# Gated convolution and linear recurrence mixer, then squared-ReLU MLP, fp32

A Trainium2 kernel in Tile, and a series of changes to it. Each change is traced through the code, then its result is given.

The kernel takes 2048 tokens in four blocks of 512, two blocks per pass of the outer loop. Each fp32 product of the projections and the MLP is three float32r matmuls over a high and a low part, and the MLP forms its blocks from seven products in the order `ORDER`. Sums of weight blocks for the second pair are prepared by a generator that `step()` advances between products, and are kept in DRAM through `put`. Temporaries share 27 slots of tag `t`, split operands 15 slots of tag `w`, and PSUM four tiles of two banks. Tile adds the waits that the tile accesses need, and `tc.issue_after(made_at["sp"])` queues the generator's DMAs behind the DMA last noted there, such as a spill or refill.

## The inputs

The reference program's inputs, by name, type and shape:

~~~text
x: float32 [1, 2048, 1024]
norm_mix_g: float32 [1, 1024]
w_in: float32 [1, 1024, 3584]
conv_w: float32 [1, 3, 512]
rnn_conv_w: float32 [1, 4, 1024]
rnn_conv_b: float32 [1, 1024]
w_a: float32 [1, 16, 64, 64]
b_a: float32 [1, 1024]
w_x: float32 [1, 16, 64, 64]
b_x: float32 [1, 1024]
lru_lambda: float32 [1, 1024]
g_norm_conv: float32 [1, 512]
g_norm_rnn: float32 [1, 1024]
w_out: float32 [1, 1536, 1024]
norm_mlp_g: float32 [1, 1024]
w_mlp_in: float32 [1, 1024, 4096]
w_mlp_out: float32 [1, 4096, 1024]
final_norm_g: float32 [1024]
~~~

## The kernel

This version passes the check below. Parts that the changes do not touch are left out, as marked.

~~~python
from contextlib import ExitStack
from itertools import chain
import concourse.bass as bass
import concourse.tile as tile
from concourse import mybir
from concourse._compat import with_exitstack
from concourse.masks import make_identity
F32 = mybir.dt.float32
F32R = mybir.dt.float32r
AF = mybir.ActivationFunctionType
ALU = mybir.AluOpType
MUL, ADD, SUB, MAX = ALU.mult, ALU.add, ALU.subtract, ALU.max
P = 128
SEQ = 2048
D = 1024
KD = D // P
TB = 512
NB = SEQ // TB
NT = TB // P
NLRU = 8
NCONV = 4
COL_B, COL_C, COL_V, COL_X, COL_G = 0, 512, 1024, 1536, 2560
DFF = 4096
NS = DFF // 512
EPS = 1e-6
TSLOTS = 27
WSLOTS = 15
WARM = 6
AHEAD = 2
OUT_AHEAD = 2
# ... lines 31 to 33 left out
IN_AHEAD = 3
SOONER = 200
PERIOD = 4
BG_FROM = 14
BG_UNITS = 24
BG_STEPS = 2
ORDER = (1, 2, 6, 5, 7, 3, 4)
def KEEP(u, n):
    return 3 <= u < n + 3
ROWS = [
# ... lines 44 to 69 left out
):
    nc = tc.nc
    V = nc.vector
# ... lines 73 to 78 left out
    cp = ctx.enter_context(tc.tile_pool(name="cp", bufs=1))
    hp = ctx.enter_context(tc.tile_pool(name="hp", bufs=2))
    tp = ctx.enter_context(tc.tile_pool(name="tp", bufs=TSLOTS))
    wp = ctx.enter_context(tc.tile_pool(name="wp", bufs=WSLOTS))
    xp = ctx.enter_context(tc.tile_pool(name="xp", bufs=3))
    sp = ctx.enter_context(tc.tile_pool(name="sp", bufs=4))
    rp = ctx.enter_context(tc.tile_pool(name="rp", bufs=1))
    dp = ctx.enter_context(
        tc.tile_pool(name="dp", bufs=2, space=bass.MemoryType.DRAM)
    )
    psp = ctx.enter_context(
        tc.tile_pool(name="psp", bufs=4, space=bass.MemoryType.PSUM)
    )
    elsewhere = set()
    def temp(name, shape=(P, 2, TB), dt=F32):
        if name in elsewhere:
            return wp.tile(list(shape), dt, tag="w", name=name)
        return tp.tile(list(shape), dt, tag="t", name=name)
    def wtile(name, shape, dt=F32):
        return wp.tile(list(shape), dt, tag="w", name=name)
    def psum(name, shape=(P, 2, TB)):
        return psp.tile(list(shape), F32, tag="ps", name=name)
    def wide(name, extra):
        return xp.tile([P, 2, TB + extra], F32, tag="x", name=name)
    def small(name):
        return sp.tile([P, NT], F32, tag=name, name=name)
    def src_col(w, col):
        v = w[:, col : col + 256].rearrange("(k p) c -> p k c", p=P)
        return [v[:, 0:4, :], v[:, 4:8, :]], (P, 4, 256)
# ... lines 108 to 116 left out
    PAIRED = 2
    UNITS = ("x0", "g0", "x1", "c0", "g1", "x2", "v0", "g2", "x3", "b0", "g3", "c1", "v1", "b1")
    COLS = dict(x=COL_X, g=COL_G, c=COL_C, v=COL_V, b=COL_B)
# ... lines 120 to 128 left out
    NU = len(UNITS) + 6
    cache = {}
    def put_by(u, tiles):
        cache[units[u][0]] = []
        for part in tiles:
            row = []
            for t in part:
                d = dp.tile(list(t.shape), F32, name="d_w")
# ... lines 137 to 141 left out
    cursor = [0]
    def load_tiles(srcs, shape, name, new):
        tiles = []
        for s in srcs:
# ... lines 146 to 148 left out
        return tiles
    def split_into(hi, lo, src, lo_engine=None):
        nc.scalar.copy(hi, src)
        return (lo_engine or V).tensor_tensor(lo, src, hi.bitcast(F32), SUB).ins
# ... lines 153 to 181 left out
    def take(nm, ahead=AHEAD, lo_engine=None):
# ... lines 183 to 191 left out
        if KEEP(u, NU):
            put_by(u, splits[u])
        return splits.pop(u)
    def passes(s, m):
        return [(s[0], m[0]), (s[0], m[1]), (s[1], m[0])]
    def mm_cols(ps, w, h, j, lo=0, hi=TB, ks=range(KD)):
        for k in ks:
            pl = passes(w, h)
            for i, (ws, hs) in enumerate(pl):
                nc.tensor.matmul(
                    ps[:, j, lo:hi],
                    ws[k // 4][:, k % 4, j * P : (j + 1) * P],
                    hs[:, k, lo:hi],
                    start=k == 0 and i == 0,
                    stop=k == KD - 1 and i == len(pl) - 1,
                )
    made = {}
    def col_unit(nm, h, ahead=AHEAD):
        if nm in made:
            return made.pop(nm)
        w = take(nm, ahead)
        if BG_UNITS <= cursor[0] < BG_UNITS + 9:
            for _ in range(BG_STEPS):
                step()
        ps = psum("ps_" + nm[0])
        for ks in (range(4), range(4, KD)):
            for j in range(2):
                mm_cols(ps, w, h, j, ks=ks)
        return ps
    def mm_rows(ps, y, w, j, t, first, final):
        pl = passes(y, w)
        for i, (ys, ws) in enumerate(pl):
            for half in range(2):
                nc.tensor.matmul(
# ... lines 226 to 228 left out
                    start=first and i == 0,
                    stop=final and i == len(pl) - 1,
                )
    ident = cp.tile([P, P], F32, name="ident")
# ... lines 233 to 235 left out
    ones_r = cp.tile([P, P], F32R, name="ones_r")
# ... lines 237 to 262 left out
    def x_half(b, t, dh):
        return xt[b, t // 2, dh][:, t % 2, :]
    def gain(src):
        g = temp("gain", (P, D))
        nc.sync.dma_start(g, src[None, :].broadcast_to([P, D]))
# ... lines 268 to 279 left out
    def keep_gates():
        for t in gates[:2]:
            d = dp.tile([P, NLRU, P], F32, name="d_gate")
# ... lines 283 to 294 left out
    prm = cp.tile([P, nrows], F32, name="prm")
# ... lines 296 to 311 left out
    warm = cp.tile([P, 1], F32, name="warm")
# ... lines 313 to 334 left out
    HALF = [slice(0, 512), slice(512, D)]
# ... lines 336 to 368 left out
    def diagonal_act(rs, n):
        hi = temp("diag_hi", (P, n, P), F32R)
        lo = temp("diag_lo", (P, n, P), F32R)
        for k in range(n):
            f = rs[:, k : k + 1]
            nc.scalar.activation(hi[:, k, :], ident, AF.Copy, scale=f)
            V.scalar_tensor_tensor(lo[:, k, :], ident, f, hi[:, k, :].bitcast(F32), MUL, SUB)
        return hi, lo
    def spread(diag, n, ps=None):
        if ps is None:
            ps = psum("bc", (P, n * P))
        for i, d in enumerate(diag):
            nc.tensor.matmul(
                ps, ones_r, d.rearrange("p n q -> p (n q)"), start=i == 0, stop=i == 1
            )
        return ps
# ... lines 385 to 389 left out
    def new_h():
        return (
            hp.tile([P, KD, TB], F32R, tag="h", name="h_hi"),
            hp.tile([P, KD, TB], F32R, tag="h", name="h_lo"),
# ... lines 394 to 480 left out
    sp4 = cp.tile(L8, F32, name="sp4")
    sp8 = cp.tile(L8, F32, name="sp8")
    l_neg = cp.tile(L8, F32, name="l_neg")
    l_u = cp.tile(L8, F32, name="l_u")
    def softplus_begin():
        l_abs = cp.tile(L8, F32, name="l_abs")
# ... lines 487 to 489 left out
    def softplus_end():
        l_d, l_w, l_w2, l_s = (cp.tile(L8, F32, name="l_" + n) for n in ("d", "w", "w2", "s"))
# ... lines 492 to 504 left out
    halo = cp.tile([P, NLRU, 3], F32, name="halo")
    haloc = cp.tile([P, NCONV, 2], F32, name="haloc")
    state = cp.tile([P, NLRU, 1], F32, name="state")
# ... lines 508 to 677 left out
    def spill(nm, t):
        d = dp.tile(list(t.shape), F32, name="d_" + nm)
        made_at["sp"] = nc.sync.dma_start(d, t).ins
        return d
    def refill(nm, d):
        t = temp(nm, tuple(d.shape))
        made_at["sp"] = nc.sync.dma_start(t, d).ins
        return t
    def split_new(src, new, nm, lo_engine=None):
        shape = list(src.shape)
        hi = new(nm + "_hi", shape, F32R)
# ... lines 689 to 691 left out
    class Up:
        def __init__(self, s, by_act=False):
            self.s = s
            self.by_act = by_act
            self.ready = {}
            self.t = {}
        def load(self, fs=range(2)):
            v = w1[:, 512 * self.s : 512 * self.s + 512].rearrange(
                "(h k p) (f c) -> f h p k c", p=P, h=2, f=2
            )
            for f in fs:
                pair = []
                for h in range(2):
                    r = wtile("w1", (P, 4, 256))
                    nc.sync.dma_start(r, v[f, h])
                    pair.append(r)
                if f == 0:
                    self.a11, self.a12 = pair
                else:
                    self.a21, self.a22 = pair
        def sums(self, i):
            tt = V.tensor_tensor
            if i == 6:
                self.s3 = wtile("s3", (P, 4, 256))
                tt(self.s3, self.a11, self.a21, SUB)
                tt(self.a21, self.a21, self.a22, ADD)
                self.s2 = self.a11
                tt(self.s2, self.a21, self.a11, SUB)
            if i == 3:
                tt(self.a12, self.a12, self.s2, SUB)
        def prepare(self, i):
            src = {1: "a11", 2: "a12", 6: "s2", 5: "a21", 7: "s3", 3: "a12", 4: "a22"}[i]
            self.ready[i] = split_new(getattr(self, src), wtile, "w")
        def multiply(self, i, H):
            w = self.ready.pop(i)
            if i in (1, 2, 5):
                ps = psum("up")
                if i == 1:
                    self.x = ps
                elif i == 2:
                    self.y = ps
                else:
                    self.w = ps
            elif i == 3:
                ps = self.w
            else:
                ps = self.x
            pl = passes(w, H[i])
            for j in range(2):
                for k in range(4):
                    for n, (ws, hs) in enumerate(pl):
                        nc.tensor.matmul(
                            ps[:, j, :],
                            ws[:, k, j * P : (j + 1) * P],
                            hs(k),
                            start=i in (1, 2, 5) and k == 0 and n == 0,
                            stop=k == 3 and n == len(pl) - 1,
                            skip_group_check=i not in (1, 2, 5),
                        )
# ... lines 751 to 755 left out
            def square(t):
                if self.s < 3 or self.by_act:
                    nc.scalar.activation(t, t, AF.Relu)
                    nc.scalar.activation(t, t, AF.Square)
                else:
                    V.scalar_tensor_tensor(t, t, 0.0, t, MAX, MUL)
# ... lines 762 to 797 left out
    class Down:
# ... lines 799 to 804 left out
        def load(self, a, home=None):
            r0 = 1024 * self.s + 512 * a
            v = w2[r0 : r0 + 512, :].rearrange(
                "(f j p) (e n) -> f e p j n", p=P, f=2, e=2
            )
            order = ((11, (0, 0)), (21, (1, 0)), (12, (0, 1)), (22, (1, 1)))
            for n, (nm, (f, e)) in enumerate(order):
                t = temp("w2") if home is None else home[:, n]
                nc.sync.dma_start(t, v[f, e])
                self.b[a, nm] = t
        def fetch(self, i, a, Z):
            self.z[i, a] = refill("z", Z[2 * self.s + a, i])
        def sums(self, a):
            tt = V.tensor_tensor
            b11, b12, b21, b22 = (self.b[a, n] for n in (11, 12, 21, 22))
            t3 = temp("t3")
            tt(t3, b22, b12, SUB)
            tt(b12, b12, b11, SUB)
            t2 = temp("t2")
            tt(t2, b22, b12, SUB)
            self.t.update({(1, a): b11, (2, a): b21, (3, a): b22, (5, a): b12, (6, a): t2, (7, a): t3})
        def last_sum(self, a):
            V.tensor_tensor(self.b[a, 21], self.b[a, 21], self.t[6, a], SUB)
            self.t[4, a] = self.b[a, 21]
        def prepare(self, i, a):
            z = split_new(self.z.pop((i, a)), wtile, "z")
            self.ready[i, a] = (z, split_new(self.t[i, a] if (i, a) in self.t else self.b[a, {1: 11, 2: 21}[i]], wtile, "w"))
        def multiply(self, i, a):
            z, w = self.ready.pop((i, a))
            if a == 0 and i in (1, 2, 5):
                ps = [psum("dn") for _ in range(2)]
                if i == 1:
                    self.x = ps
                elif i == 2:
                    self.y = ps
                else:
                    self.w = ps
            ps = {2: "y", 5: "w", 3: "w"}.get(i, "x")
            ps = getattr(self, ps)
            pl = passes(z, w)
            for t in range(NT):
                for p in range(2):
                    for n, (zs, ws) in enumerate(pl):
                        nc.tensor.matmul(
                            ps[t // 2][:, t % 2, :],
                            zs[:, p, t * P : (t + 1) * P],
                            ws[:, p, :],
                            start=i in (1, 2, 5) and a == 0 and p == 0 and n == 0,
                            stop=a == 1 and p == 1 and n == len(pl) - 1,
                            skip_group_check=i not in (1, 2, 5),
                        )
        def multiply_last(self, after):
            pl = []
            for a in range(2):
                z, w = self.ready.pop((4, a))
                pl.append(passes(z, w))
            for t in (0, 2, 1, 3):
                for a in range(2):
                    for p in range(2):
                        for n, (zs, ws) in enumerate(pl[a]):
                            nc.tensor.matmul(
                                self.x[t // 2][:, t % 2, :],
                                zs[:, p, t * P : (t + 1) * P],
                                ws[:, p, :],
                                start=False,
                                stop=a == 1 and p == 1 and n == 2,
                                skip_group_check=True,
                            )
                after(t, self.x[t // 2][:, t % 2, :])
        def drain(self, i, b):
            def add(b, dh, ps):
                for th in range(2):
                    V.tensor_add(xt[b, th, dh], ps[th], xt[b, th, dh])
# ... lines 878 to 891 left out
    class Finish:
# ... lines 893 to 896 left out
        def square(self, t, dh, junk):
            nc.scalar.activation(
                junk, x_half(self.b, t, dh), AF.Square, accum_out=self.ss[dh][:, t : t + 1]
            )
        def first(self):
# ... lines 902 to 907 left out
            V.tensor_scalar(self.ss[self.dh], self.ss[self.dh], 1.0 / D, EPS, MUL, ADD)
        def add(self, t, ps):
            dh = 1 - self.dh
            if ps is not None:
                V.tensor_add(x_half(self.b, t, dh), ps, x_half(self.b, t, dh))
            self.square(t, dh, self.junk[:, dh])
        def factors(self, t0, n):
            dh = 1 - self.dh
            tt = slice(t0, t0 + n)
# ... lines 917 to 935 left out
            V.tensor_mul(rs, s, q)
        def rows(self, t0, n):
            dh = 1 - self.dh
            for t in range(t0, t0 + n):
# ... lines 940 to 947 left out
        def tiles(self, other):
            held = []
            def end(t):
                self.factors(t, 1)
                self.rows(t, 1)
            def take_tile(t, ps):
                self.add(t, ps)
                if t == 0:
                    other.factors(0, NT)
                if t in (0, 2):
                    other.rows(t, 2)
                if held:
                    end(held.pop())
                held.append(t)
                if t == NT - 1:
                    end(held.pop())
            return take_tile
    bcs = [cp.tile([P, TB], F32, name="bcs%d" % i) for i in range(2)]
# ... lines 966 to 999 left out
    def mixers(b, h, early=None):
# ... lines 1001 to 1053 left out
        y1 = split_y(ysB[1], "g_norm_rnn", 2)
        ysA[1], accA = conv_b(1, h, accA, u)
        return ysA, [yB, y1] + ysB[2:], accA, accB
    def conv_stats(acc):
        fold(acc)
        return stats(acc, 512, "A")
    HALVES = {
        "x0": ("x0", "x1"), "x1": ("x2", "x3"), "g0": ("g0", "g1"), "g1": ("g2", "g3"),
        "c": ("c0", "c1"), "v": ("v0", "v1"), "b": ("b0", "b1"),
    }
    PORDER = ("x0", "g0", "x1", "g1", "c", "v", "b")
    sums_of = {}
    in_mlp = []
    def prepare_sums():
        tt = V.tensor_tensor
        W = [P, 4, 256]
        def load(nm, f, k):
            t = xp.tile(W, F32, tag="x", name="w_in") if in_mlp else temp("w_in", W)
            unit = HALVES[nm][f]
            nc.sync.dma_start(t, src_col(w_in, COLS[unit[0]] + 256 * int(unit[1]))[0][k])
            return t
        def split(src):
            hi = temp("sum_hi", W, F32R)
            split_into(hi, src.bitcast(F32R), src)
            return hi
        def put(nm, i, hi, src):
            row = []
            for t in (hi.bitcast(F32), src):
                d = dp.tile(W, F32, name="d_sum")
                nc.sync.dma_start(d, t)
                row.append(d)
            sums_of[nm, i] = row
        for nm in PORDER:
            a11, a21 = load(nm, 0, 0), load(nm, 1, 0)
            yield
            a22 = load(nm, 1, 1)
            yield
            s3 = temp("s3", W)
            tt(s3, a11, a21, SUB)
            tt(a21, a21, a22, ADD)
            yield
            tt(a11, a21, a11, SUB)
            hi = split(s3)
            yield
            put(nm, 7, hi, s3)
            a12 = load(nm, 0, 1)
            hi = split(a21)
            yield
            put(nm, 5, hi, a21)
            tt(a12, a12, a11, SUB)
            yield
            hi = split(a11)
            yield
            put(nm, 6, hi, a11)
            hi = split(a12)
            yield
            put(nm, 3, hi, a12)
            yield
    OUT_ROWS = (("oB0", "oB1", "oA0"), ("oB2", "oB3", "oA1"))
    out_sums = {}
    def prepare_out_sums():
        tt = V.tensor_tensor
        W = [P, 2, TB]
        def load(g, kh, dh):
            t = xp.tile(W, F32, tag="x", name="w_out") if in_mlp else temp("w_out", W)
            nm = OUT_ROWS[kh][g]
            row = 256 * int(nm[2]) + (512 if nm[1] == "B" else 0)
            v = w_out[row : row + 256, :].rearrange("(j p) n -> p j n", p=P)
            nc.sync.dma_start(t, v[:, :, 512 * dh : 512 * dh + 512])
            return t
        def split(src):
            hi = temp("sum_hi", W, F32R)
            split_into(hi, src.bitcast(F32R), src)
            return hi
        def put(i, g, hi, src):
            row = []
            for t in (hi.bitcast(F32), src):
                d = dp.tile(W, F32, name="d_sum")
                nc.sync.dma_start(d, t)
                row.append(d)
            out_sums[i, g] = row
        for g in range(3):
            b12, b11 = load(g, 0, 1), load(g, 0, 0)
            yield
            b22 = load(g, 1, 1)
            yield
            t3 = temp("t3", W)
            tt(t3, b22, b12, SUB)
            tt(b12, b12, b11, SUB)
            yield
            tt(b22, b22, b12, SUB)
            hi = split(t3)
            yield
            put(7, g, hi, t3)
            b21 = load(g, 1, 0)
            hi = split(b12)
            yield
            put(5, g, hi, b12)
            tt(b21, b21, b22, SUB)
            hi = split(b22)
            yield
            put(6, g, hi, b22)
            hi = split(b21)
            yield
            put(4, g, hi, b21)
    def step():
        with tc.issue_after(made_at["sp"]):
            steps[0] += next(background, 0) is None
    class In(Up):
        def load(self, i):
            if (self.s, i) in sums_of:
                ds = sums_of[self.s, i]
            else:
                f, k = {1: (0, 0), 2: (0, 1), 4: (1, 1)}[i]
                ds = [part[k] for part in cache[HALVES[self.s][f]]]
            row = []
            for d, nm in zip(ds, ("w_hi", "w_lo")):
                t = wtile(nm, (P, 4, 256), F32R)
                nc.sync.dma_start(t.bitcast(F32), d)
                row.append(t)
            self.ready[i] = tuple(row)
    LAST = (6, 7, 4, 5, 3)
    def mixers2(b, H, rest, st):
# ... lines 1177 to 1189 left out
        todo = {}
        def at(n, fn, *args):
            todo.setdefault(min(n, len(seq) - 1), []).append((fn, *args))
        def square(y, q):
            return nc.scalar.activation(q, y, AF.Square).ins
        def add_rows(acc, n, q):
            if not acc:
                acc.append(temp("acc"))
# ... lines 1198 to 1205 left out
        def spill_y(y):
            d = dp.tile(list(y.shape), F32, name="d_y")
            nc.scalar.dma_start(d, y)
            return d
        class Chain:
            def __init__(self, pr, n):
                self.key, self.c0 = (pr, n), 2 * pr
            def conv(self, j):
# ... lines 1214 to 1219 left out
                for k in range(1, 4):
                    stt(o, src[:, j, k : k + TB], par("rnn_conv_w", 8 * k + c), o, MUL, ADD)
            def split(self):
                self.hl = lru_split(self.xr)
            def gates(self, j):
# ... lines 1225 to 1276 left out
            def out(self):
# ... lines 1278 to 1284 left out
                yB[n][pr] = spill_y(s)
            def add(self):
                add_rows(accB, self.key[1], v_of.pop(self.key))
        chains = [Chain(m // 2, m % 2) for m in range(8)]
        for at_n in range(PERIOD, PERIOD * 11):
            m, phase = divmod(at_n, PERIOD)
            def put(m, name, *args):
                if 0 <= m < len(chains):
                    at(at_n, getattr(chains[m], name), *args)
# ... lines 1294 to 1306 left out
        for m, ch in enumerate(chains):
            first = {0: 4, 1: 8, 2: 9}.get(m, PERIOD * m)
            for j in range(2):
# ... lines 1310 to 1312 left out
                pieces.insert(names.index("gates") if "gates" in names else 0, (ch.conv, j))
        def gelu(key):
            nc.scalar.activation(s_of[key], s_of[key], AF.Gelu_apprx_tanh)
        for n, key in ((4, (0, 0)), (14, (0, 1)), (14, (1, 1)), (27, (2, 0)), (30, (2, 1)), (30, (3, 1))):
            at(n, gelu, key)
        def with_halo(t, hal, c0, n):
            m = hal.shape[2]
            nc.gpsimd.tensor_copy(t[:, :, 0:m], hal[:, c0 : c0 + 2, :])
            nc.gpsimd.tensor_copy(hal[:, c0 : c0 + 2, :], t[:, :, TB : TB + m])
        def new(kind, pr, n):
            if kind == "x":
                t = x_in[pr, n] = wide("xr_in", 3)
                return t[:, :, 3:]
            if kind == "g":
                t = s_of[pr, n] = temp("s")
            elif kind == "c":
                if (pr, n) == (0, 0):
                    t = gc[pr, n] = wide("gc_x", 0)
                else:
                    t = gc[pr, n] = temp("gc" if n else "gc0")
            elif kind == "v":
                t = x_in[pr, n] = wide("cv", 2)
                return t[:, :, 2:]
            else:
                t = temp("bq")
            return t
        def complete(at_n, kind, k, f, n, t, ps):
# ... lines 1340 to 1356 left out
            elif kind == "v":
                g = gc.pop((pr, n))
                if t is None:
                    t = new(kind, pr, n)
                    V.tensor_mul(t, ps, g)
                else:
                    V.tensor_mul(t, t, g)
                for key in keys:
                    cv = x_in.pop(key)
                    with_halo(cv, haloc, 2 * pr, n)
                    def taps(key=key, cv=cv):
                        us[key] = conv_taps(2 * pr, cv)
                    todo.setdefault(at_n, []).append((taps,))
            else:
                u = us.pop((pr, n))
                if t is None:
                    t = new(kind, pr, n)
                    V.tensor_mul(u, ps, u)
                else:
                    V.tensor_mul(u, t, u)
                square(u, t)
                yA[n][pr] = u
                at(at_n + 1, add_rows, accA, n, t)
        def drain(at_n, p, kind, k, i):
            part = {1: (0, 0), 2: (0, 0), 6: (0, 1), 3: (0, 1), 5: (1, 1), 7: (1, 1)}
            held = (1, 6, 7 if kind in "vb" else 5)
            if i == 4:
                complete(at_n, kind, k, 1, 0, None, p.x)
                return
            f, n = part[i]
            ps = p.y if i == 2 else p.w if i in (5, 3) else p.x
            if i in held:
                p.t[f, n] = new(kind, 2 * k + f, n)
                nc.scalar.copy(p.t[f, n], ps)
            else:
                t = p.t[f, n]
                V.tensor_add(t, ps, t)
                complete(at_n, kind, k, f, n, t, None)
        for n in range(-IN_AHEAD, len(seq)):
            m = n + IN_AHEAD
            if m < len(seq):
                ins[seq[m][0]].load(seq[m][1])
            if n < 0:
                continue
            nm, i = seq[n]
            k = int(nm[1]) if nm[0] in "xg" else 0
            p = ins[nm]
            p.multiply(i, H)
            drain(n, p, nm[0], k, i)
            for fn, *args in todo.pop(n, ()):
                fn(*args)
            rest(n)
            for fn, *args in todo.pop(n, ()):
                fn(*args)
    def w_out_rows(b, ysB, accB, during):
        po = [psum("po") for _ in range(NT)]
        held = []
        for pr in range(4):
            w = take("oB%d" % pr, ahead=1 if pr == 1 else OUT_AHEAD)
            y = ysB[pr]
            if pr < 2:
# ... lines 1418 to 1420 left out
            for t in range(NT):
                if pr < 2 and t == 3:
                    held.append((y, w))
                    continue
                for j in range(2):
                    mm_rows(po[t], y, w, j, t, pr == 0 and j == 0, pr == 3 and j == 1)
            if pr == 0 and b + 1 == PAIRED:
                next_part(b + 2, 8, po[3][:, 1, :])
            if pr == 1:
# ... lines 1430 to 1447 left out
    def w_out_conv(b, ysA, rA, ahead, after, held=1, between=None):
# ... lines 1449 to 1455 left out
        for t in range(NT):
            po = psum("po")
            for pr in range(2):
                for j in range(2):
# ... lines 1460 to 1465 left out
            n_xs, root = norm_tile(b, t, gmlp)
            xs.append(n_xs)
            if t % 2:
                for dh in range(2):
                    keep_x[b, t // 2, dh] = spill("x2", xt[b, t // 2, dh])
            if t and t - 1 < NT - held:
                with tc.issue_after(root):
                    after(t - 1, xs[t - 1])
        return xs
    background = chain(prepare_sums(), prepare_out_sums())
    steps = [0]
    keep_x = {}
    H = {}
    hs = {}
    def operand(i, tiles):
        H[i] = tuple((lambda k, n=n: tiles[n][k // 2][:, k % 2, :]) for n in range(2))
        return tiles
    def new_operand(i):
        return operand(i, [[temp("H%d" % i, dt=F32R) for _ in range(2)] for _ in range(2)])
    def split_pair(i, srcs):
        t = new_operand(i)
        for q in range(2):
            split_into(t[0][q], t[1][q], srcs[q])
    def first_operands():
        r = []
        for i in (1, 2):
            w = hp.tile([P, 2, 4, TB], F32R, tag="h", name="H%d" % i)
            operand(i, [[w[:, n, 2 * q : 2 * q + 2] for q in range(2)] for n in range(2)])
            r.append(w)
        return r
    def split_first(ws, n, src):
        i, q = n // 2, n % 2
        ks = slice(2 * q, 2 * q + 2)
# ... lines 1499 to 1502 left out
    def later_operands(n, r0, r1, t2):
        if n == 4:
            for q in range(2):
                V.tensor_tensor(r1[q], r1[2 + q], r1[q], SUB)
            split_pair(7, r1[:2])
        if n == 5:
            split_pair(3, r1[2:])
        if n == 6:
            for q in range(2):
                V.tensor_tensor(r0[2 + q], r0[2 + q], t2[q], SUB)
            split_pair(4, r0[2:])
    def rows(name, n):
        return rp.tile([P, n], F32, tag=name, name=name)
    def stats_of(acc, n, ps):
        for t in range(NT):
            nc.tensor.matmul(
                ps[:, t : t + 1],
                acc[:, n, t * P : (t + 1) * P],
                ones[:, 0:1],
                start=True,
                stop=True,
            )
    def rstd_rows(ps, channels, nm):
        n = ps.shape[1]
        a, s, q, r = (rows(k + nm, n) for k in "asqr")
        V.tensor_scalar(a, ps, 1.0 / channels, EPS, MUL, ADD)
        nc.scalar.activation(s, a, AF.Sqrt)
        V.reciprocal(s, s)
        V.tensor_mul(q, s, s)
        V.tensor_mul(q, q, a)
        V.tensor_scalar(q, q, -0.5, 1.5, MUL, ADD)
        V.tensor_mul(r, s, q)
        return r, a
    class WOut:
# ... lines 1537 to 1539 left out
        def load(self, i, g):
            row = []
            for n in range(2):
                t = wtile("w_o", (P, 2, TB), F32R)
                if i > 3:
                    nc.sync.dma_start(t.bitcast(F32), out_sums[i, g][n])
                else:
                    parts = cache[OUT_ROWS[i > 1][g]][n]
                    c = 512 * (i == 3)
                    for j in range(2):
                        nc.sync.dma_start(t[:, j].bitcast(F32), parts[j][:, 0, c : c + 512])
                row.append(t)
            self.w[i, g] = row
        def split(self, i, g, src):
            hi, lo = temp("y_hi", dt=F32R), temp("y_lo", dt=F32R)
            split_into(hi, lo, src)
            self.y[i, g] = hi, lo
        def multiply(self, i, t, ps, gs, first, final):
            n = 0
            for g in gs:
                for j in range(2):
                    for k, (ys, ws) in enumerate(passes(self.y[i, g], self.w[i, g])):
                        n += 1
                        nc.tensor.matmul(
                            ps[t // 2][:, t % 2, :],
                            ys[:, j, t * P : (t + 1) * P],
                            ws[:, j, :],
                            start=first and n == 1,
                            stop=final and n == 6 * len(gs),
                            skip_group_check=True,
                        )
        def add(self, i, t, ps, rB):
            n, dh = {1: (0, 0), 2: (0, 0), 6: (0, 1), 5: (1, 1), 3: (0, 1), 7: (1, 1), 4: (1, 0)}[i]
            xv = x_half(self.b + n, t, dh)
            c = n * NT + t
            V.scalar_tensor_tensor(xv, ps[t // 2][:, t % 2, :], rB[:, c : c + 1], xv, MUL, ADD)
    def load_x_half(b, dh):
        for th in range(2):
            r = temp("x")
            r0 = b * TB + th * 256
            nc.sync.dma_start(
                r,
                x[r0 : r0 + 256, dh * 512 : dh * 512 + 512].rearrange("(t p) d -> p t d", p=P),
            )
            xt[b, th, dh] = r
# ... lines 1585 to 1588 left out
    def pair_before_mlp(b, ups):
# ... lines 1590 to 1596 left out
        def load(n):
            for i, g in todo[:n]:
                o.load(i, g)
            del todo[:n]
        def rest(n):
# ... lines 1602 to 1607 left out
            if n == 39:
                for k in range(2):
                    raws_y = hp.tile([P, 4, 2, TB], F32, tag="h", name="y_raw")
# ... lines 1611 to 1618 left out
            if n == 42:
                ps = psum("sps", (P, 2 * NT))
                for k in range(2):
                    stats_of(st["accB"][0], k, ps[:, k * NT : k * NT + NT])
                st["rB"], st["aB"] = rstd_rows(ps, D, "B")
                sums(0, wtile)
            if n == 43:
                for g in B:
                    o.split(2, g, y[0, 1, g])
                load(1)
            if n == 44:
                load(1)
            if n == 46:
                Y[1] = psum("wo_y")
                quotient(0)
                load(1)
            if n == 47:
                load(1)
            if n == 48:
                spread(st["diag"], NT, Y[1][:, 1, :])
        B = (0, 1)
        Y = [None, None]
        s1 = {}
        def fetch(k, prs):
            for pr in prs:
                nc.sync.dma_start(y[k, pr // 2, pr % 2], st["yB"][k][pr])
        def quotient(k):
            ps = Y[1][:, 0, :NT]
            stats_of(st["accA"][0], k, ps)
            q, _ = rstd_rows(ps, 512, "A%d" % k)
            cols = slice(k * NT, k * NT + NT)
            V.tensor_mul(q, q, st["rB"][:, cols])
            V.tensor_mul(q, q, st["aB"][:, cols])
            st["diag"] = diagonal_act(q, NT)
        def sums(g, new):
            s1[g] = new("s1", (P, 2, TB))
            tt(s1[g], y[1, 0, g], y[1, 1, g], ADD)
            tt(y[1, 0, g], y[0, 0, g], y[1, 0, g], SUB)
        def second_sum(g):
            tt(y[0, 0, g], s1[g], y[0, 0, g], SUB)
        def fourth_sum(g):
            tt(y[0, 1, g], y[0, 1, g], y[0, 0, g], SUB)
        def scale(n, k, row):
            t = y[n, k, 2]
            for j in range(2):
                V.scalar_tensor_tensor(
                    t[:, j, :], t[:, j, :], par("g_norm_conv", 2 * k + j), row, MUL, MUL
                )
        mixers2(b, H, rest, st)
        elsewhere.clear()
        rB = st["rB"]
        for n in range(2):
            for k in range(2):
                y[n, k, 2] = st["yA"][n][k]
        X = [psum("wo_x") for _ in range(2)]
        load(2)
        for k in range(2):
            scale(0, k, Y[1][:, 1, :])
            o.split(1 + k, 2, y[0, k, 2])
        for t in range(NT):
            o.multiply(1, t, X, B, True, False)
        load_x_half(b, 0)
        quotient(1)
        sums(1, temp)
        for t0 in (0, 2):
            for t in (t0, t0 + 1):
                o.multiply(1, t, X, (2,), False, True)
            if t0 == 0:
                second_sum(0)
            for t in (t0, t0 + 1):
                o.add(1, t, X, rB)
        second_sum(1)
        Y[0] = psum("wo_y")
        o.multiply(2, 0, Y, range(3), True, True)
        spread(st["diag"], NT, Y[1][:, 1, :])
        load(3)
        for g in B:
            o.split(6, g, y[0, 0, g])
        o.multiply(2, 1, Y, range(3), True, True)
        for k in range(2):
            scale(1, k, Y[1][:, 1, :])
        for t in range(2):
            o.add(2, t, Y, rB)
        sums(2, temp)
        second_sum(2)
        o.split(6, 2, y[0, 0, 2])
        for t in (2, 3):
            o.multiply(2, t, Y, range(3), True, True)
        for t in (2, 3):
            o.add(2, t, Y, rB)
        load_x_half(b, 1)
        load_x_half(b + 1, 1)
        TORDER = (0, 2, 1, 3)
        def product(i, ps, first, behind):
            for n, t in enumerate(TORDER):
                o.multiply(i, t, ps, range(3), first, True)
                o.add(i, t, ps, rB)
                behind(n, t)
        def prepare(i, src, n):
            if n == 0:
                load(3)
            if n < 3:
                o.split(i, n, src[n])
        def of(n, k):
            return [y[n, k, g] for g in range(3)]
# ... lines 1724 to 1728 left out
        Y = [psum("wo_w") for _ in range(2)]
# ... lines 1730 to 1774 left out
    def mlp(b, ups, r0, r1, t2, rest, xs, turns_at, prepared):
        Z = {}
# ... lines 1777 to 1781 left out
        for n in range(-LEAD1, len(seq)):
# ... lines 1783 to 1786 left out
            if 0 <= m < len(seq):
                ups[seq[m][0]].sums(seq[m][1])
            if n == -LEAD1:
                ups[1].load((0,))
                ups[0].load((1,))
            if n < 0:
                continue
            s, i = seq[n]
            ups[s].multiply(i, H)
            if s == NS - 1 and i in (3, 4):
                downs[0].prepare(1, i - 3)
            ups[s].drain(i, Z)
            if n == 0:
                ups[2].load((0,))
            for t in turns_at.get(n, ()):
                rest(t, xs[t])
            if n == 4:
                ups[1].load((1,))
            later_operands(n, r0, r1, t2)
            if b < PAIRED and BG_FROM <= n < len(seq) - 9 and i != 3:
                step()
                if i == 2:
                    step()
            if i == 3 and s == 0:
                ups[2].load((1,))
            if i == 5 and s >= 2 and s + 1 < NS:
                ups[s + 1].load()
            if s == NS - 1:
                if i in (1, 2):
                    if i == 2:
                        downs[0].fetch(1, 0, Z)
                        downs[0].fetch(1, 1, Z)
                    downs[0].load(i - 1, hp.tile([P, 4, 2, 512], F32, tag="h", name="w2_first"))
                if i == 6:
                    downs[0].fetch(2, 0, Z)
                    downs[0].fetch(2, 1, Z)
                if i == 5:
                    downs[0].sums(0)
                if i == 7:
                    downs[0].sums(1)
                    downs[0].fetch(6, 0, Z)
                if i == 3:
                    for th in range(2):
                        xt[b, th, 0] = refill("x2", keep_x[b, th, 0])
        more = b + 2 < NB
        seq = [(s, i, a) for s in range(NS // 2) for i in ORDER for a in range(2)]
        fetched = 5
        for n in range(-LEAD2, len(seq)):
            m = n + LEAD2
            if m < len(seq):
                s, i, a = seq[m]
                if m > 1:
                    downs[s].prepare(i, a)
                if i == 1 and s:
                    downs[s].sums(a)
                if i == 2:
                    downs[s].last_sum(a)
            for at, bb, dh in ((1, b, 1), (3, b + 1, 1), (9, b + 1, 0)):
                if n == at:
                    for th in range(2):
                        xt[bb, th, dh] = refill("x2", keep_x[bb, th, dh])
            if n < 0:
                continue
            while fetched < min(n + LEAD2 + 3, len(seq)):
                s, i, a = seq[fetched]
                downs[s].fetch(i, a, Z)
                fetched += 1
            s, i, a = seq[n]
            end = s == NS // 2 - 1
            if not (end and i == 4):
                downs[s].multiply(i, a)
                if a == 1:
                    downs[s].drain(i, b)
            elif a == 1:
                downs[s].multiply_last(ends[1].tiles(ends[0]))
            if i == 7 and s + 1 < NS // 2:
                downs[s + 1].load(a)
            if more and n > 6 and (s < NS // 2 - 1 or i in (1, 2)):
                step()
            if more and s == NS // 2 - 1:
                if (i, a) == (6, 1):
                    load_xt(b + 2)
                    hw = first_operands()
                if i in (7, 3):
# ... lines 1871 to 1893 left out
    for b in range(0, NB, 2):
        ups = [Up(s, b < PAIRED) for s in range(NS)]
        if b < PAIRED:
# ... lines 1897 to 1904 left out
            raw0 = [temp("raw0") for _ in range(4)]
            xs = w_out_conv(b, ysA, conv_stats(accA), 2, lambda t, xs: turn(xs, t, raw0))
            h = nxt["h"]
            h0 = []
            keep_gates()
            def early():
                turn(xs[-1], NT - 1, raw0)
                h0.extend(spill("h0", r) for r in raw0)
            ysA, ysB, accA, accB = mixers(b + 1, h, early)
            r0 = []
            hw = []
            def during(pr):
                if pr == 0:
                    r0.extend(refill("h0", d) for d in h0)
                    hw.extend(first_operands())
                split_first(hw, pr, r0[pr])
                if pr == 3:
                    ups[0].load((0,))
            w_out_rows(b + 1, ysB, accB, during)
            rA = conv_stats(accA)
            r1, t2, rest = turns(r0)
            with tc.manual_schedule(engines={nc.tensor.engine}):
                xs = w_out_conv(b + 1, ysA, rA, 1, rest, 2)
                mlp(b, ups, r0, r1, t2, rest, xs, {0: (2,), 1: (3,)}, 0)
        else:
# ... lines 1930 to 1936 left out
_INS = ["x", "w_in", "w_out", "norm_mlp_g", "w_mlp_in", "w_mlp_out", "final_norm_g",
        "x_t", "rows_t", "gate_w"]
_OUTS = [((1, 2048, 1024), "float32")]
def kernel(**inputs):
    import numpy as _np
    import concourse.bacc as _bacc
    import concourse.tile as _tile
# ... lines 1944 to 1963 left out
    for name in _INS:
# ... lines 1965 to 1967 left out
        args.append(nc.dram_tensor(f"in_{name}_dram", a.shape, _mybir.dt.from_np(a.dtype), kind="ExternalInput").ap())
    for i, (shape, dtype) in enumerate(_OUTS):
        dt = _mybir.dt.from_np(_np.dtype(dtype))
        args.append(nc.dram_tensor(f"out_{i}_dram", shape, dt, kind="ExternalOutput").ap())
# ... lines 1972 to 1976 left out
~~~

## The check

Each version is built for the chip and then run in the instruction-level simulator with its race detector on. The run must end, and the outputs must be finite and agree with the reference within bounds. A version can fail by a data race (a PSUM bank conflict among them), a semaphore race, a deadlock, NaN or inf, wrong values, a read of memory that it has not written, or a refusal by the build. The simulator fills memory that was never written with NaN and refuses most reads of bytes that still belong to an earlier tile. Tile gives a tile its slot at its first write; tiles of one tag take their slots in the order in which the code first writes them, while other ready work may be reordered; a deadlock over slots is found when the kernel is built.

## Change 1, to the kernel above

~~~diff
--- before.py
+++ after.py
@@ -1092,11 +1092,11 @@
             tt(s3, a11, a21, SUB)
             tt(a21, a21, a22, ADD)
             yield
+            a12 = load(nm, 0, 1)
             tt(a11, a21, a11, SUB)
             hi = split(s3)
             yield
             put(nm, 7, hi, s3)
-            a12 = load(nm, 0, 1)
             hi = split(a21)
             yield
             put(nm, 5, hi, a21)
@@ -1133,14 +1133,14 @@
                 row.append(d)
             out_sums[i, g] = row
         for g in range(3):
-            b12, b11 = load(g, 0, 1), load(g, 0, 0)
+            b12, b11, b22 = load(g, 0, 1), load(g, 0, 0), load(g, 1, 1)
             yield
-            b22 = load(g, 1, 1)
             yield
             t3 = temp("t3", W)
             tt(t3, b22, b12, SUB)
             tt(b12, b12, b11, SUB)
             yield
+            b21 = load(g, 1, 0)
             tt(b22, b22, b12, SUB)
             hi = split(t3)
             yield
@@ -1650,10 +1650,14 @@
             V.tensor_mul(q, q, st["rB"][:, cols])
             V.tensor_mul(q, q, st["aB"][:, cols])
             st["diag"] = diagonal_act(q, NT)
-        def sums(g, new):
+        def first_sum(g, new):
             s1[g] = new("s1", (P, 2, TB))
             tt(s1[g], y[1, 0, g], y[1, 1, g], ADD)
+        def third_sum(g):
             tt(y[1, 0, g], y[0, 0, g], y[1, 0, g], SUB)
+        def sums(g, new):
+            first_sum(g, new)
+            third_sum(g)
         def second_sum(g):
             tt(y[0, 0, g], s1[g], y[0, 0, g], SUB)
         def fourth_sum(g):
@@ -1674,36 +1678,44 @@
         load(2)
         for k in range(2):
             scale(0, k, Y[1][:, 1, :])
-            o.split(1 + k, 2, y[0, k, 2])
+            hi, lo = temp("y_hi", dt=F32R), temp("y_lo", dt=F32R)
+            nc.scalar.copy(hi, y[0, k, 2])
+            if k == 0:
+                first_sum(1, temp)
+            else:
+                third_sum(1)
+            tt(lo, y[0, k, 2], hi.bitcast(F32), SUB)
+            o.y[1 + k, 2] = hi, lo
         for t in range(NT):
             o.multiply(1, t, X, B, True, False)
         load_x_half(b, 0)
+        Y[0] = psum("wo_y")
         quotient(1)
-        sums(1, temp)
-        for t0 in (0, 2):
-            for t in (t0, t0 + 1):
-                o.multiply(1, t, X, (2,), False, True)
-            if t0 == 0:
-                second_sum(0)
-            for t in (t0, t0 + 1):
-                o.add(1, t, X, rB)
         second_sum(1)
-        Y[0] = psum("wo_y")
+        for t in range(NT):
+            o.multiply(1, t, X, (2,), False, True)
         o.multiply(2, 0, Y, range(3), True, True)
         spread(st["diag"], NT, Y[1][:, 1, :])
-        load(3)
+        row = bcs[1]
         for g in B:
             o.split(6, g, y[0, 0, g])
+        nc.scalar.copy(row, Y[1][:, 1, :])
+        load(3)
+        for k in range(2):
+            scale(1, k, row)
+        for t in range(NT):
+            o.add(1, t, X, rB)
         o.multiply(2, 1, Y, range(3), True, True)
-        for k in range(2):
-            scale(1, k, Y[1][:, 1, :])
+        sums(2, temp)
+        second_sum(2)
+        for t in (2, 3):
+            o.multiply(2, t, Y, range(3), True, True)
+        hi, lo = temp("y_hi", dt=F32R), temp("y_lo", dt=F32R)
+        nc.scalar.copy(hi, y[0, 0, 2])
         for t in range(2):
             o.add(2, t, Y, rB)
-        sums(2, temp)
-        second_sum(2)
-        o.split(6, 2, y[0, 0, 2])
-        for t in (2, 3):
-            o.multiply(2, t, Y, range(3), True, True)
+        tt(lo, y[0, 0, 2], hi.bitcast(F32), SUB)
+        o.y[6, 2] = hi, lo
         for t in (2, 3):
             o.add(2, t, Y, rB)
         load_x_half(b, 1)
@@ -1804,8 +1816,7 @@
                 ups[1].load((1,))
             later_operands(n, r0, r1, t2)
             if b < PAIRED and BG_FROM <= n < len(seq) - 9 and i != 3:
-                step()
-                if i == 2:
+                for _ in range(1 + (n % 3 != 0)):
                     step()
             if i == 3 and s == 0:
                 ups[2].load((1,))
~~~

The change moves weight loads earlier in the background generators, reorders sums, splits, products and adds in `pair_before_mlp`, reads the second row through `bcs[1]`, and repaces `step()` in `mlp`. Two things are to be checked: whether every `y[0, 0, g]` has been through `second_sum(g)` before `o.split(6, ...)` reads it, and whether `bcs[1]` keeps the spread row until both `scale(1, k, row)` calls have read it.

`second_sum(g)` replaces `y[0, 0, g]` by `s1[g]` minus its old value. The diff deletes the call for group 0 together with the loop `for t0 in (0, 2):`. What remains is `second_sum(1)` ahead of the `(2,)` products and `second_sum(2)` after `sums(2, temp)`. For group 0, `rest` still runs `sums(0, wtile)` at `n == 42`, which writes only `s1[0]` and `y[1, 0, 0]`. Then `o.split(6, g, y[0, 0, g])` runs for `B = (0, 1)`, so `o.y[6, 0]` receives the unsummed block.

`bcs[1]` is written by `nc.scalar.copy(row, Y[1][:, 1, :])` after the spread, and both `scale(1, k, row)` calls follow it; Tile makes them wait for the copy. Product 2 overwrites `Y[1][:, 1, :]` only at t = 3, behind the copy. This place holds. The doubled `b21 = load(g, 1, 0)` fetches the same rows twice and changes no value.

Every access is ordered, yet product 6 multiplies a wrong operand for the 256 channels of group 0, and finite wrong sums are added to `xt`.

Verdict: it gives wrong values.

Result: the version gave wrong values.

~~~text
output 0 (1, 2048, 1024): relative error 6.581e-01 (under 2e-2 is asked for); farthest at (0, 1840, 781): 68.1468505859375 for -44.83636474609375
~~~

## Change 2, to the kernel above

This one passes the check and is taken as given; later changes start from it.

~~~diff
--- before.py
+++ after.py
@@ -1084,19 +1084,18 @@
                 row.append(d)
             sums_of[nm, i] = row
         for nm in PORDER:
-            a11, a21 = load(nm, 0, 0), load(nm, 1, 0)
+            a11, a21, a22 = load(nm, 0, 0), load(nm, 1, 0), load(nm, 1, 1)
             yield
-            a22 = load(nm, 1, 1)
             yield
             s3 = temp("s3", W)
             tt(s3, a11, a21, SUB)
             tt(a21, a21, a22, ADD)
             yield
+            a12 = load(nm, 0, 1)
             tt(a11, a21, a11, SUB)
             hi = split(s3)
             yield
             put(nm, 7, hi, s3)
-            a12 = load(nm, 0, 1)
             hi = split(a21)
             yield
             put(nm, 5, hi, a21)
@@ -1133,19 +1132,18 @@
                 row.append(d)
             out_sums[i, g] = row
         for g in range(3):
-            b12, b11 = load(g, 0, 1), load(g, 0, 0)
+            b12, b11, b22 = load(g, 0, 1), load(g, 0, 0), load(g, 1, 1)
             yield
-            b22 = load(g, 1, 1)
             yield
             t3 = temp("t3", W)
             tt(t3, b22, b12, SUB)
             tt(b12, b12, b11, SUB)
             yield
+            b21 = load(g, 1, 0)
             tt(b22, b22, b12, SUB)
             hi = split(t3)
             yield
             put(7, g, hi, t3)
-            b21 = load(g, 1, 0)
             hi = split(b12)
             yield
             put(5, g, hi, b12)
@@ -1376,7 +1374,7 @@
                     V.tensor_mul(u, t, u)
                 square(u, t)
                 yA[n][pr] = u
-                at(at_n + 1, add_rows, accA, n, t)
+                todo.setdefault(at_n + 1, []).append((add_rows, accA, n, t))
         def drain(at_n, p, kind, k, i):
             part = {1: (0, 0), 2: (0, 0), 6: (0, 1), 3: (0, 1), 5: (1, 1), 7: (1, 1)}
             held = (1, 6, 7 if kind in "vb" else 5)
@@ -1408,6 +1406,8 @@
             rest(n)
             for fn, *args in todo.pop(n, ()):
                 fn(*args)
+        for fn, *args in todo.pop(len(seq)):
+            fn(*args)
     def w_out_rows(b, ysB, accB, during):
         po = [psum("po") for _ in range(NT)]
         held = []
@@ -1636,6 +1636,7 @@
                 load(1)
             if n == 48:
                 spread(st["diag"], NT, Y[1][:, 1, :])
+                second_sum(0)
         B = (0, 1)
         Y = [None, None]
         s1 = {}
@@ -1643,17 +1644,21 @@
             for pr in prs:
                 nc.sync.dma_start(y[k, pr // 2, pr % 2], st["yB"][k][pr])
         def quotient(k):
-            ps = Y[1][:, 0, :NT]
+            ps = Y[1 - k][:, 0, :NT]
             stats_of(st["accA"][0], k, ps)
             q, _ = rstd_rows(ps, 512, "A%d" % k)
             cols = slice(k * NT, k * NT + NT)
             V.tensor_mul(q, q, st["rB"][:, cols])
             V.tensor_mul(q, q, st["aB"][:, cols])
             st["diag"] = diagonal_act(q, NT)
-        def sums(g, new):
+        def first_sum(g, new):
             s1[g] = new("s1", (P, 2, TB))
             tt(s1[g], y[1, 0, g], y[1, 1, g], ADD)
+        def third_sum(g):
             tt(y[1, 0, g], y[0, 0, g], y[1, 0, g], SUB)
+        def sums(g, new):
+            first_sum(g, new)
+            third_sum(g)
         def second_sum(g):
             tt(y[0, 0, g], s1[g], y[0, 0, g], SUB)
         def fourth_sum(g):
@@ -1674,36 +1679,44 @@
         load(2)
         for k in range(2):
             scale(0, k, Y[1][:, 1, :])
-            o.split(1 + k, 2, y[0, k, 2])
+            hi, lo = temp("y_hi", dt=F32R), temp("y_lo", dt=F32R)
+            nc.scalar.copy(hi, y[0, k, 2])
+            if k == 0:
+                first_sum(1, temp)
+            else:
+                third_sum(1)
+            tt(lo, y[0, k, 2], hi.bitcast(F32), SUB)
+            o.y[1 + k, 2] = hi, lo
         for t in range(NT):
             o.multiply(1, t, X, B, True, False)
         load_x_half(b, 0)
+        Y[0] = psum("wo_y")
         quotient(1)
-        sums(1, temp)
-        for t0 in (0, 2):
-            for t in (t0, t0 + 1):
-                o.multiply(1, t, X, (2,), False, True)
-            if t0 == 0:
-                second_sum(0)
-            for t in (t0, t0 + 1):
-                o.add(1, t, X, rB)
         second_sum(1)
-        Y[0] = psum("wo_y")
+        for t in range(NT):
+            o.multiply(1, t, X, (2,), False, True)
         o.multiply(2, 0, Y, range(3), True, True)
         spread(st["diag"], NT, Y[1][:, 1, :])
-        load(3)
+        row = bcs[1]
         for g in B:
             o.split(6, g, y[0, 0, g])
+        nc.scalar.copy(row, Y[1][:, 1, :])
+        load(3)
+        for k in range(2):
+            scale(1, k, row)
+        for t in range(NT):
+            o.add(1, t, X, rB)
         o.multiply(2, 1, Y, range(3), True, True)
-        for k in range(2):
-            scale(1, k, Y[1][:, 1, :])
+        sums(2, temp)
+        second_sum(2)
+        for t in (2, 3):
+            o.multiply(2, t, Y, range(3), True, True)
+        hi, lo = temp("y_hi", dt=F32R), temp("y_lo", dt=F32R)
+        nc.scalar.copy(hi, y[0, 0, 2])
         for t in range(2):
             o.add(2, t, Y, rB)
-        sums(2, temp)
-        second_sum(2)
-        o.split(6, 2, y[0, 0, 2])
-        for t in (2, 3):
-            o.multiply(2, t, Y, range(3), True, True)
+        tt(lo, y[0, 0, 2], hi.bitcast(F32), SUB)
+        o.y[6, 2] = hi, lo
         for t in (2, 3):
             o.add(2, t, Y, rB)
         load_x_half(b, 1)
@@ -1804,8 +1817,7 @@
                 ups[1].load((1,))
             later_operands(n, r0, r1, t2)
             if b < PAIRED and BG_FROM <= n < len(seq) - 9 and i != 3:
-                step()
-                if i == 2:
+                for _ in range(1 + (n % 3 != 0)):
                     step()
             if i == 3 and s == 0:
                 ups[2].load((1,))
@@ -1837,10 +1849,10 @@
                 s, i, a = seq[m]
                 if m > 1:
                     downs[s].prepare(i, a)
-                if i == 1 and s:
-                    downs[s].sums(a)
-                if i == 2:
-                    downs[s].last_sum(a)
+                if s and a == 0 and i in (1, 2):
+                    downs[s].sums(i - 1)
+                if a == 0 and i in (6, 5):
+                    downs[s].last_sum(i == 5)
             for at, bb, dh in ((1, b, 1), (3, b + 1, 1), (9, b + 1, 0)):
                 if n == at:
                     for th in range(2):
@@ -1861,7 +1873,7 @@
                 downs[s].multiply_last(ends[1].tiles(ends[0]))
             if i == 7 and s + 1 < NS // 2:
                 downs[s + 1].load(a)
-            if more and n > 6 and (s < NS // 2 - 1 or i in (1, 2)):
+            if more and n > 6 and (a == 0 or i == 6) and (s < NS // 2 - 1 or i in (1, 2)):
                 step()
             if more and s == NS // 2 - 1:
                 if (i, a) == (6, 1):
~~~

## Change 3, on top of change 2

~~~diff
--- before.py
+++ after.py
@@ -1084,8 +1084,9 @@
                 row.append(d)
             sums_of[nm, i] = row
         for nm in PORDER:
-            a11, a21, a22 = load(nm, 0, 0), load(nm, 1, 0), load(nm, 1, 1)
+            a11, a21 = load(nm, 0, 0), load(nm, 1, 0)
             yield
+            a22 = load(nm, 1, 1)
             yield
             s3 = temp("s3", W)
             tt(s3, a11, a21, SUB)
~~~

The change moves the load of `a22` in `prepare_sums` out of the group's first step into its second, leaving the other loads and the number of yields alone. Two things are to be checked: whether `a22` and `a12` each get a slot that no DMA queued behind them must first release, and whether `a22` has landed before `tt(a21, a21, a22, ADD)` reads it.

With `in_mlp` filled, `load` draws from tag `x` with three slots. Step 1 now takes two, for `a11` and `a21`, and step 2 takes the third for `a22`. The previous group's last `put(nm, 3, hi, a12)` stands in its ninth step, so all its releases are queued ahead. Step 3 reads `a22` for the last time in `tt(a21, a21, a22, ADD)` on VectorE, and `a12` in step 4 takes that slot; no later DMA is needed. `a21`, `a11` and `a12` leave with the puts of steps 6, 8 and 9.

With `in_mlp` empty the same lifetimes fall on tag `t`. With `s3` and `hi` the peak is five, in step 4. Step 1 holds one slot fewer than in the version it starts from, and no step holds more.

`a22` is written by one DMA in step 2 and read in step 3. Tile records the access, so the add waits for that DMA's semaphore; the Trainium skill's DMA page says the full count of 16 means all data has landed. Nine yields remain, so the calls needed are unchanged.

Verdict: it passes the check.

Result: the version passed the check.

## Change 4, on top of change 2

~~~diff
--- before.py
+++ after.py
@@ -1849,10 +1849,10 @@
                 s, i, a = seq[m]
                 if m > 1:
                     downs[s].prepare(i, a)
-                if s and a == 0 and i in (1, 2):
-                    downs[s].sums(i - 1)
-                if a == 0 and i in (6, 5):
-                    downs[s].last_sum(i == 5)
+                if i == 1 and s:
+                    downs[s].sums(a)
+                if i == 2:
+                    downs[s].last_sum(a)
             for at, bb, dh in ((1, b, 1), (3, b + 1, 1), (9, b + 1, 0)):
                 if n == at:
                     for th in range(2):
@@ -1873,7 +1873,7 @@
                 downs[s].multiply_last(ends[1].tiles(ends[0]))
             if i == 7 and s + 1 < NS // 2:
                 downs[s + 1].load(a)
-            if more and n > 6 and (a == 0 or i == 6) and (s < NS // 2 - 1 or i in (1, 2)):
+            if more and n > 6 and (s < NS // 2 - 1 or i in (1, 2)):
                 step()
             if more and s == NS // 2 - 1:
                 if (i, a) == (6, 1):
~~~

The change calls `Down.sums(a)` and `last_sum(a)` for each half at that half's own products 1 and 2, and lets `step()` run for both halves in the second loop of `mlp`. Two things are to be checked: whether `self.b[a, 21]` stays unmodified until `prepare(2, a)` has read it, and whether the `TSLOTS` slots can serve `t2`, `t3`, `sum_hi` and the refills in first-write order.

In a trip, `downs[s].prepare(i, a)` stands above `if i == 2:`, so product 2 of half `a` splits `self.b[a, 21]` before `last_sum(a)` subtracts in place. Tile orders that write behind both reads of the split. `self.t[6, a]` exists, because `sums(a)` ran in trip (1, a), two trips earlier, or in the first loop for s = 0. `sums` itself writes only `b12`, `t3` and `t2`. The result is read by `prepare(4, a)`, ten trips on.

For the slots, count what is live in code order. The `x2` refills hold 8. At product 7 the next `Down` loads 8 `w2` tiles while at most four operands of products 3 and 4 are unsplit: 12. After both `sums` it is six `b` tiles and four of `t2`, `t3`: 10. `fetch` runs to `n + LEAD2 + 3` and `prepare` to `n + LEAD2`, so two `z` tiles wait. The background holds at most two, an `s3` or `t3` and a `sum_hi`, since with `in_mlp` filled its loads draw from tag `x`.

That is at most 8 + 12 + 2 + 2 = 24, below `TSLOTS`. First writes follow code order, so each waits only for readers on earlier lines.

Verdict: it passes the check.

Result: the version passed the check.
